# A change to a kernel

A Trainium2 kernel in raw Bass. Each change is traced through the code before it is run; then its result is given, and at the end why.

## The inputs

From the reference program:

~~~python
D_MODEL = 1024
BATCH = 1
SEQ = 256
DEPTH = 1
CHUNK = 64
EPS = 1e-6
A_HEADS = 8
A_DK = 128
A_DV = 128
A_QK = A_HEADS * A_DK
A_V = A_HEADS * A_DV
CONV_W = 4
CONV_CH = 2 * A_QK + A_V
B_HEADS = 8
B_DK = 128
B_DV = 128
B_K = B_HEADS * B_DK
B_V = B_HEADS * B_DV
IN_SPLITS = (A_QK, A_QK, A_V, A_HEADS, A_HEADS, A_V, B_K, B_V, B_K, B_V, D_MODEL, D_MODEL)
IN_WIDTH = 3 * A_QK + 2 * A_V + 2 * A_HEADS + 2 * B_K + 2 * B_V + 2 * D_MODEL
N_KEYS = 128
N_EXPERTS = N_KEYS * N_KEYS
P_HEADS = 8
P_DKEY = 256
P_DHALF = P_DKEY // 2
P_TOPK = 16
P_TOKEN_BLOCK = 128
DEPTH_2 = 2
N_MIXERS = 2
N_POOL_LAYERS = (DEPTH_2 + 1) // 2
N_ATTN_LAYERS = DEPTH_2 // 2
ALPHA = (2.0 * DEPTH_2) ** 0.25
BETA = (8.0 * DEPTH_2) ** -0.25
LN_EPS = 1e-5
POOL_WINDOWS = (2, 4, 8, 16)
N_GROUPS = len(POOL_WINDOWS)
GROUP_W = D_MODEL // N_GROUPS
HEAD_DIM = 64
N_HEADS = D_MODEL // (2 * HEAD_DIM)
V_DIM = 2 * HEAD_DIM
D_ATTN = N_HEADS * V_DIM
Q_BLOCK = 128
NUM_BUCKETS = 32
def setup_inputs(seed=0):
    out = dict(first_inputs(seed))
    for name, value in second_inputs(seed + 1).items():
        if name != "x":
            out[name + "_2"] = value
    return out
def setup_inputs(seed=0):
    import zlib
    import numpy as np
    out = dict(_drawn_inputs(seed))
    spreads = {}
    factors = {'a_onorm': 3.794,
     'b_lower_bound': 4.545,
     'b_onorm': 3.921,
     'final_norm': 2.739,
     'pool_scale_2': 8.0,
     'subln_g_2': 8.0}
    for name, (base, spread) in spreads.items():
        noise = np.random.default_rng([zlib.crc32(name.encode()), seed]).standard_normal(out[name].shape)
        drawn = base * np.exp(spread * noise) if base else spread * noise
        out[name] = jnp.asarray(drawn.astype(out[name].dtype))
    for name, factor in factors.items():
        out[name] = (out[name] * factor).astype(out[name].dtype)
    return out
~~~

## The kernel

This version passes the check below. Parts that the changes do not touch are left out, as marked.

~~~python
from contextlib import ExitStack
import numpy as np
import concourse.bass as bass
from concourse import mybir
F32 = mybir.dt.float32
I32 = mybir.dt.int32
U32 = mybir.dt.uint32
ALU = mybir.AluOpType
ACT = mybir.ActivationFunctionType
AX_X = mybir.AxisListType.X
P = 128
D = 1024
T = 256
TILES = T // P
KC = D // P
# ... lines 16 to 21 left out
TOPK = 16
P_HEADS = 8
SLOTS = P_HEADS * TOPK
D_FF = 2816
FF_T = D_FF // P
# ... lines 27 to 36 left out
HALF = 512
FF_PANELS = FF_T // 2
# ... lines 39 to 46 left out
PLAN = [("conv", _n["conv"])]
# ... lines 48 to 53 left out
def first_of(plan):
    first, total = {}, 0
    for name, n in plan:
        first[name] = total
        total += n
    return first, total
FIRST, N_PANELS = first_of(PLAN)
IN_WALL, WALL_PANELS = first_of(WEIGHTS)
COUNT = dict(PLAN)
WALL_AT = [IN_WALL[x.split(".")[0]] + q for x, n in PLAN for q in range(n)]
# ... lines 64 to 96 left out
GATE_A, Q_A, K_A, V_A, F_B, I_B, Q_B, GATE_B, MIX_A, MIX_B = range(PARTS)
# ... lines 98 to 108 left out
class Signal:
    def __init__(self, ctx, nc, name):
        self.sem = ctx.enter_context(nc.semaphore(name))
        self.base = 0
    def count(self, n):
        return self.sem, self.base + n
class Chain:
    def __init__(self, ctx, nc, name):
        self.sem = ctx.enter_context(nc.semaphore(name))
        self.n, self.turn = 0, 0
    def next(self):
        self.n += 1
        return self.sem
    def made(self, behind=0):
        return self.sem, self.turn + (self.n - behind)
# ... lines 124 to 145 left out
class Core:
    def __init__(self, nc, ctx, dram):
        self.nc, self.dram = nc, dram
        self.sb = lambda name, shape, dt=F32: ctx.enter_context(nc.sbuf_tensor(name, shape, dt))
        self.panels = self.sb("panels", [P, 2, PANEL])
# ... lines 151 to 153 left out
        self.xT = self.sb("xT", [P, KC, T])
# ... lines 155 to 157 left out
        self.ps = ctx.enter_context(nc.psum_tensor("ps", [P, 8, HALF], F32))
        sig = lambda name: Signal(ctx, nc, name)
        self.panel_loaded = [sig("panel_loaded0"), sig("panel_loaded1")]
        self.half_done = sig("half_done")
        self.panel_done = sig("panel_done")
        self.bank_read = [sig(f"bank_read{b}") for b in range(4)]
        self.bank_uses = [1] * 4
        self.pair_full = [sig("pair_full0"), sig("pair_full1")]
        self.pair_read = [sig("pair_read0"), sig("pair_read1")]
        for p in self.pair_read:
            p.base = 1
        self.turned = sig("turned")
        self.loaded, self.consts_loaded = sig("loaded"), sig("consts_loaded")
        self.stored = sig("stored")
        self.x_loaded = sig("x_loaded")
# ... lines 173 to 178 stand in the diff
        self.flags, self.risen = {}, {}
        self.uses_at = {}
        self.row_sums = self.sb("row_sums", [P, TILES, 2])
        self.named, self.raised = {}, {}
        self.act_chain = Chain(ctx, nc, "act_chain")
        self.dve_chain = Chain(ctx, nc, "dve_chain")
        self.w_bt = self.sb("w_bt", [P, KC, 16])
        self.w_conv = self.sb("w_conv", [P, 3 * HEADS, CONV_W])
        self.bt = self.sb("bt", [P, 32])
        self.ctx = ctx
    def next(self, name):
        if name not in self.named:
            self.named[name] = Signal(self.ctx, self.nc, name)
        self.raised[name] = self.raised.get(name, 0) + 1
        return self.named[name].sem
# ... lines 194 to 204 left out
    def at(self, name, m=0, n=1):
        return self.flag(name), PER_TILE.get(name, 1) * m + n
# ... lines 207 to 214 left out
        for at, row in ((NORM_G, f"ln_{name[:-1]}_g{name[-1]}"), (NORM_B, f"ln_{name[:-1]}_b{name[-1]}")):
# ... lines 216 to 218 left out
    def area(self, at, *shape):
        n = int(np.prod(shape))
        v = self.main[:, at:at + n]
        if len(shape) == 2:
            return v.rearrange("p (a b) -> p a b", a=shape[0])
        if len(shape) == 3:
            return v.rearrange("p (a b c) -> p a b c", a=shape[0], b=shape[1])
        return v
    def part(self, m, n):
        return self.area(PARTS * D * m + D * n, HEADS, P)
    def row(self, m, n):
        return self.area(PARTS * D * m + D * n, D)
    def stream(self, sp, name, less=0):
        first, n = FIRST[name] + 2, min(COUNT[name], N_PANELS - FIRST[name] - 2) - less
        wall = self.dram["wall"]
        at = WALL_AT[first:first + max(n, 0)]
        if n // 2 > 1 and at == list(range(at[0], at[0] + n)):
            pair = wall[at[0]:at[0] + n // 2 * 2].rearrange("(g s) p n -> g s p n", s=2)
            with sp.Fori(0, n // 2) as i:
                for par in range(2):
                    slot = (first + par) % 2
                    sp.wait_ge(self.panel_done.sem, 2 * i + (first + par - 1))
                    sp.dma_start(self.panels[:, slot, :], pair[i, par])\
                      .then_inc(self.panel_loaded[slot].sem, 16)
            loaded = n // 2 * 2
        else:
            loaded = 0
        for q in range(loaded, n):
# ... lines 247 to 252 stand in the diff
            sp.dma_start(self.panels[:, at % 2, :], self.dram["wall"][WALL_AT[at]])\
              .then_inc(self.panel_loaded[at % 2].sem, 16)
    def wait_panel(self, pe, name, i, par):
        first = FIRST[name]
        slot = (first + par) % 2
        pe.wait_ge(self.panel_loaded[slot].sem, 16 * i + 16 * ((first + par) // 2 + 1))
        return slot
    def panel_of(self, pe, name, q):
        return self.wait_panel(pe, name, q // 2, q % 2)
    def products(self, pe, name, actT, channel_major):
        first = FIRST[name]
        base = list(self.bank_uses)
        def body(i, par):
            slot = self.wait_panel(pe, name, i, par)
            w = self.panels[:, slot, :].rearrange("p (k n) -> p k n", k=KC)
            for j in range(2):
                bank = 2 * slot + j
                pe.wait_ge(self.bank_read[bank].sem, i + base[bank])
# ... lines 271 to 280 left out
                mm.then_inc((self.half_done if j == 0 else self.panel_done).sem, 1)
# ... lines 282 to 284 left out
        first = FIRST[name]
# ... lines 286 to 288 left out
    def product_beside(self, pe, m, n):
# ... lines 290 to 292 left out
        else:
# ... lines 294 to 296 left out
            pe.wait_ge(self.bank_read[bank].sem, self.bank_uses[bank])
# ... lines 298 to 301 left out
            mm.then_inc((self.half_done if j == 0 else self.panel_done).sem, 1)
        self.uses_at[name] = list(self.bank_uses)
    def read_beside(self, act, m, n):
        name, q, j = BESIDE[m][n]
        bank = 2 * ((FIRST[name] + q) % 2)
        x = name.split(".")[0]
        if x in EARLY:
            act.wait_ge(self.panel_done.sem, FIRST[name] + q + 1)
        else:
            done = self.half_done if j == 0 else self.panel_done
            bank += j
            act.wait_ge(done.sem, (HALF_AT[name] if j == 0 else FIRST[name]) + q + 1)
        if x == "b_q":
            ins = act.activation(self.part(m, Q_B)[:, 4 * q:4 * q + 4, :],
                                 self.ps[:, bank, :].rearrange("p (k t) -> p k t", k=4), ACT.Silu)
        else:
# ... lines 318 to 322 left out
            ins = act.activation(self.row(j, at)[:, q * HALF:(q + 1) * HALF], self.ps[:, bank, :], func)
        ins.then_inc(self.bank_read[bank].sem, 1)
    def product_of_tile(self, pe, name, q, actT, channel_major):
        slot = self.wait_panel(pe, name, q // 2, q % 2)
        w = self.panels[:, slot, :].rearrange("p (k n) -> p k n", k=KC)
        bank = 2 * slot
        pe.wait_ge(self.bank_read[bank].sem, self.bank_uses[bank])
# ... lines 330 to 339 left out
        mm.then_inc(self.panel_done.sem, 1)
# ... lines 341 to 343 left out
    def evacuate(self, eng, name, read, halves=(0, 1)):
        first = FIRST[name]
        def body(i, par):
            slot = (first + par) % 2
            for j in halves:
# ... lines 349 to 351 left out
                read(i, par, j, 2 * slot + j).then_inc(self.bank_read[2 * slot + j].sem, 1)
        pairs(eng, COUNT[name], body)
def turn(c, pe, src):
    for n in range(4):
        pe.wait_ge(c.bank_read[n].sem, c.bank_uses[n])
# ... lines 357 to 363 left out
def turn_tile(c, pe, src):
    for n in (0, 2):
        pe.wait_ge(c.bank_read[n].sem, c.bank_uses[n])
# ... lines 367 to 371 left out
def read_turned_tile(c, act, dst, nth):
    for n in (0, 2):
        act.wait_ge(*c.turned.count(2 * nth + n // 2 + 1))
        act.activation(dst[:, 2 * n:2 * n + 4, :], c.ps[:, n, :].rearrange("p (k t) -> p k t", k=4),
                       ACT.Copy).then_inc(c.bank_read[n].sem, 1)
def wait_turned_tile_read(c, pe):
    for n in (0, 2):
        pe.wait_ge(c.bank_read[n].sem, c.bank_uses[n])
def read_turned(c, eng, dst, nth):
    for n in range(4):
        eng.wait_ge(*c.turned.count(4 * nth + n + 1))
        out = dst[:, 2 * n:2 * n + 2, :].rearrange("p k t -> p (k t)")
        eng.activation(out, c.ps[:, n, :], ACT.Copy).then_inc(c.bank_read[n].sem, 1)
def wait_turned_read(c, pe):
    for n in range(4):
        pe.wait_ge(c.bank_read[n].sem, c.bank_uses[n])
def rms_norm(c, first=False):
# ... lines 389 to 395 left out
    with nc.Block() as block:
        @block.sync
        def _(sp):
            if first:
                for m in range(TILES):
                    sp.dma_start(c.x[:, m, :], c.dram["x"][m]).then_inc(c.x_loaded.sem, 16)
                sp.dma_start(g, c.dram["norm1"]).then_inc(c.loaded.sem, 16)
                sp.dma_start(c.mat("ident"), c.dram["mats"][:, MAT["ident"], :]).then_inc(c.loaded.sem, 16)
                sp.dma_start(c.w_conv[:, :, :], c.dram["w_conv"]).then_inc(c.loaded.sem, 16)
                sp.dma_start(c.w_bt[:, :, :], c.dram["w_bt"]).then_inc(c.loaded.sem, 16)
                for n in range(2):
                    sp.dma_start(c.panels[:, n, :], c.dram["wall"][n]).then_inc(c.panel_loaded[n].sem, 16)
# ... lines 408 to 415 left out
        def _(act):
            if first:
                for n in range(4):
                    act.sem_inc(c.bank_read[n].sem, 1)
# ... lines 420 to 422 left out
            for m in range(TILES):
                act.activation(squared[:, m, :], c.x[:, m, :], ACT.Square,
                               accum_out=squares[:, m:m + 1]).then_inc(c.next("square"), 1)
            act.wait_ge(*c.count("variance"))
            act.activation(root, variance, ACT.Sqrt).then_inc(c.next("root"), 1)
# ... lines 428 to 430 left out
        def _(dve):
            dve.wait_ge(*c.count("square", TILES))
            dve.tensor_scalar(variance, squares, 1.0 / D, EPS, ALU.mult, ALU.add).then_inc(c.next("variance"), 1)
            dve.wait_ge(*c.count("root"))
            dve.reciprocal(scale, root).then_inc(c.dve_chain.next(), 1)
            dve.wait_ge(*c.dve_chain.made())
# ... lines 437 to 440 left out
            for m in range(TILES):
                dve.scalar_tensor_tensor(out=out[:, m, :], in0=c.x[:, m, :], scalar=scale[:, m:m + 1],
                                         in1=g, op0=ALU.mult, op1=ALU.mult).then_inc(c.next("normed"), 1)
# ... lines 444 to 454 left out
class Project:
    def __init__(self, c):
        self.raw = c.area(SCRATCH, 3 * HEADS, T + 4)
        self.main = c.main[:, 0:SCRATCH].rearrange("p (m n t) -> p m n t", m=TILES, t=P)
        self.bt = c.ps[:, 4, 0:32]
# ... lines 460 to 477 left out
def project_scalar(c, act):
    t = Project(c)
    act.wait_ge(*c.at("zeros"))
    def silu(n):
        act.wait_ge(*c.at("conv", 0, n + 1))
        x = t.main[:, :, HEADS * (Q_A + n):HEADS * (Q_A + n + 1), :]
        act.activation(x, x, ACT.Silu).then_inc(c.act_chain.next(), 1)
    for q in range(COUNT["conv"]):
        for j in range(2):
            bank = 2 * ((FIRST["conv"] + q) % 2) + j
            if j == 0:
                act.wait_ge(c.half_done.sem, HALF_AT["conv"] + q + 1)
            else:
                act.wait_ge(c.panel_done.sem, FIRST["conv"] + q + 1)
            act.activation(t.raw[:, 4 * q + 2 * j:4 * q + 2 * j + 2, 3:3 + T],
                           c.ps[:, bank, :].rearrange("p (k t) -> p k t", k=2),
                           ACT.Copy).then_inc(c.bank_read[bank].sem, 1)
# ... lines 495 to 497 left out
    act.activation(c.bt[:, :], t.bt, ACT.Copy).then_inc(c.up("bt"), 1)
    silu(2)
    act.wait_ge(*c.act_chain.made())
    act.wait_ge(*c.consts_loaded.count(16 * 8))
def project_vector(c, dve):
    t = Project(c)
    dve.memset(t.raw[:, :, 0:3], 0.0).then_inc(c.up("zeros"), 1)
    for q in range(COUNT["conv"]):
        for j in range(2):
            bank = 2 * ((FIRST["conv"] + q) % 2) + j
            dve.wait_ge(c.bank_read[bank].sem, c.conv_uses[bank] + q // 2 + 1)
            at = 4 * q + 2 * j
            for tap in range(CONV_W):
                for k in range(2):
# ... lines 512 to 514 left out
                    if tap == 0:
                        ins = dve.tensor_scalar(out, src, w, None, ALU.mult)
                    else:
                        dve.wait_ge(*c.dve_chain.made(behind=1))
                        ins = dve.scalar_tensor_tensor(out=out, in0=src, scalar=w, in1=out,
                                                       op0=ALU.mult, op1=ALU.add)
                    ins.then_inc(c.dve_chain.next(), 1)
        if q % 2:
            dve.wait_ge(*c.dve_chain.made())
# ... lines 524 to 526 left out
class Units:
    def __init__(self, c, names):
        self.c, self.names = c, list(names)
        self.at = {x: i for i, x in enumerate(self.names)}
        assert len(self.at) == len(self.names)
        self.n = 0
# ... lines 533 to 562 left out
def gated_norm_vector(c, dve, of, m, o, gate, which, stat, squared):
    def step(ins):
        ins.then_inc(c.dve_chain.next(), 1)
        dve.wait_ge(*c.dve_chain.made())
# ... lines 567 to 574 left out
    dve.tensor_tensor(gate, gate, along(stat[:, 24:32], DH), ALU.mult).then_inc(c.up(f"{of}_done"), 1)
# ... lines 576 to 588 left out
class Experts:
    def __init__(self, c, ctx):
        nc = c.nc
        self.c = c
        self.diags = [c.row(0, DIAGS)[:, P * n:P * (n + 1)] for n in range(DIAG_RING)]
        self.experts, self.gates, self.dots_at, self.weights = (
            c.area(KEPT + 256 * n, TILES, SLOTS) for n in range(4))
        sem = lambda name: ctx.enter_context(nc.semaphore(name))
        self.dotted, self.added, self.summed = sem("row_dotted"), sem("row_added"), sem("row_summed")
        self.gelu_made, self.weight_made, self.diag_made = sem("gelu_made"), sem("weight_made"), sem("diag_made")
        flat = c.panels.rearrange("p s n -> p (s n)")
        in_panels = [flat[:, UV * n:UV * (n + 1)] for n in range(4)]
        in_tile0 = [c.area(UV * n, UV) for n in range(4)]
        in_tile1 = [c.area(PARTS * D + D + UV * n, UV) for n in range(3)]
        in_scratch = [c.area(SCRATCH + UV * n, UV) for n in range(6)]
        self.bufs = in_panels + in_tile0 + in_tile1 + in_scratch
        self.row_in = [sem(f"row_in{n}") for n in range(len(self.bufs))]
        self.panel_bufs, end = range(4), 2 * SLOTS
        self.spans = {n: [(PANELS_FROM, PANELS_UNTIL), (SLOTS, end)] for n in self.panel_bufs}
        self.spans.update({n: [(CHOICE_FREE, end)] for n in range(4, 7)})
        self.spans.update({7: [(0, end)], 8: [(DELTA_FREE, end)], 9: [(PARTS_FROM, end)], 10: [(PARTS_FROM, end)]})
        self.spans.update({n: [] for n in range(11, 14)})
        self.spans.update({14: [(0, end)], 15: [(0, end)], 16: [(0, end)]})
        self.place()
        self.at_engine = {"pool": 0, "dve": 0, "act": 0, "pe": 0}
# ... lines 614 to 616 left out
        self.buf_of, self.before, self.turn = [], [], []
# ... lines 618 to 635 left out
    def gpsimd(self, pool):
        for r in range(2 * SLOTS):
# ... lines 638 to 642 left out
            if r in (PANELS_FROM, SLOTS):
                last = "b_q.1" if r == PANELS_FROM else "w_pq.1"
                pool.wait_ge(self.c.panel_done.sem, FIRST[last] + COUNT[last])
# ... lines 646 to 670 left out
    def add(self, dve, r):
# ... lines 672 to 675 left out
        if q == 0:
            dve.wait_ge(self.c.panel_done.sem, FIRST[f"w_pq.{m}"] + COUNT[f"w_pq.{m}"])
            ins = dve.tensor_scalar(y, v, self.weights[:, m, q:q + 1], None, ALU.mult)
        else:
            dve.wait_ge(self.added, r // ADD_EVERY)
            ins = dve.scalar_tensor_tensor(out=y, in0=v, scalar=self.weights[:, m, q:q + 1], in1=y,
                                           op0=ALU.mult, op1=ALU.add)
        ins.then_inc(self.added, 1)
# ... lines 684 to 716 left out
    def sum(self, pe, r):
        m, q = divmod(r, SLOTS)
        v = self.bufs[self.buf_of[r]][:, D:UV]
        banks = [1 - m, 3 - m]
# ... lines 721 to 724 left out
        for half, b in enumerate(banks):
# ... lines 726 to 737 left out
        for half in range(2):
# ... lines 739 to 753 left out
class Delta:
    def __init__(self, c, m):
        slot = lambda n: c.area(SCRATCH + D * n, HEADS, P)
        self.gate, self.qT, self.kT, self.vT = (c.part(m, a) for a in (GATE_A, Q_A, K_A, V_A))
        self.k_t, self.g_run, self.decay, self.N, self.a_qk, self.X, self.Y, self.PX, self.N_l = (
            slot(n) for n in range(9))
        self.squares, self.roots = (self.N, self.a_qk), (self.X, self.Y)
        self.b_diag, self.kb, self.wT, self.u, self.o = self.N_l, self.g_run, self.decay, self.X, self.X
        self.v_t = self.v_new = self.vT
        self.q_dec, self.e_cols, self.k_dec = self.qT, self.PX, self.k_t
        self.S = slot(STATE_A)
        sm = c.small
        self.beta, self.z, self.z_abs, self.lnp, self.g = (
            sm[:, 16 * n:16 * n + 16].rearrange("p (m h) -> p m h", m=TILES) for n in range(5))
        self.neg_a, self.a_log, self.dt_bias = sm[:, 80:88], c.small[:, A_LOG:A_LOG + 8], c.small[:, A_LOG + 8:A_LOG + 16]
        self.e_g, self.bg = sm[:, 96:128], sm[:, 160:168]
        self.stat = sm[:, 176 + 32 * m:208 + 32 * m]
        self.un = lambda name: f"delta{m}.{name}"
# ... lines 772 to 834 left out
    def step(ins):
        ins.then_inc(c.dve_chain.next(), 1)
        dve.wait_ge(*c.dve_chain.made())
# ... lines 838 to 843 left out
        step(dve.scalar_tensor_tensor(out=t.g, in0=t.z, scalar=0.0, in1=t.lnp, op0=ALU.max, op1=ALU.add))
        dve.wait_ge(*c.at("exp_a"))
        step(dve.scalar_tensor_tensor(out=t.g, in0=t.g, scalar=-1.0, in1=spread(t.neg_a, TILES),
                                      op0=ALU.mult, op1=ALU.mult))
# ... lines 848 to 932 left out
    ones, ident, after = c.mat("ones"), c.mat("ident"), c.mat("after")
# ... lines 934 to 966 left out
        mm = pe.matmul(un.view(name("g_rows"), 2)[:, 0, 8 * n:8 * n + 8], c.mat(mat),
                       t.g[:, m, :], start=True, stop=True)
# ... lines 969 to 1026 left out
class Hgrn:
    def __init__(self, c, m):
        self.gate, self.f, self.v, self.qT = (c.part(m, a) for a in (GATE_B, F_B, I_B, Q_B))
        slot = lambda n: c.area(SCRATCH + D * n, HEADS, P)
        if m == 0:
            slots = [slot(9), slot(10), slot(11)] + [c.part(0, a) for a in (Q_A, K_A, V_A)]
        else:
            slots = [slot(n) for n in range(6)]
        self.both, self.a_qk, self.log_f, self.k_t, self.kT, self.span = slots
        self.lb, self.lb1 = c.part(1, I_B), c.part(1, Q_B)
        self.e_b, self.q_dec, self.k_dec, self.o, self.squared = (
            self.span, self.both, self.kT, self.log_f, self.a_qk)
        self.S = slot(STATE_B)
        self.stat = c.small[:, 304 + 32 * m:336 + 32 * m]
        self.un = lambda name: f"hgrn{m}.{name}"
# ... lines 1042 to 1050 left out
    act.activation(t.k_t, t.f, ACT.Copy, scale=-1.0, bias=1.0).then_inc(c.up("k_b"), 1)
# ... lines 1052 to 1083 left out
    def step(ins):
        ins.then_inc(c.dve_chain.next(), 1)
        dve.wait_ge(*c.dve_chain.made())
# ... lines 1087 to 1152 left out
        mm = pe.transpose(un.view(name("k_t"))[:, h, :], t.k_t[:, h, :], c.mat("ident"))
# ... lines 1154 to 1171 left out
        mm = pe.matmul(un.view(name("to_end"), 2)[:, b, :], c.mat("after"),
                       flat(t.log_f)[:, b * HALF:(b + 1) * HALF], start=True, stop=True)
# ... lines 1174 to 1192 left out
class Tile:
    def __init__(self, c, m):
        base = SCRATCH if m else 0
        slot = lambda n, *shape: c.area(base + D * n, *shape)
        self.o_a, self.o_b, self.g_a, self.g_b = (c.row(m, a) for a in (GATE_A, GATE_B, MIX_A, MIX_B))
        self.aT, self.bT, self.mixT = (slot(n, KC, P) for n in (1, 2, 3))
        self.norm_row, self.squared = slot(4, D), slot(5, D)
        self.h2, self.x = c.row(m, H2), c.x[:, m, :]
        self.h2T = c.xT[:, :, m * P:(m + 1) * P]
        self.stat = c.small[:, 400 + 4 * m:404 + 4 * m]
        at = lambda n, *shape: c.area(base + 512 * n, *shape)
        self.qT = [at(n, 4, P) for n in (0, 1)]
        self.scores = [at(n, 4, N_KEYS) for n in (2, 3)]
        self.keys = slot(2, 2 * P_HEADS, N_KEYS)
        self.left, self.cand = at(8, 4, N_KEYS), at(9, 2, TOPK * TOPK)
        self.cand_left, self.hot = at(10, 2, TOPK * TOPK), at(8, 2, TOPK, TOPK)
        tops = base + 512 * 11
        self.top, self.best = c.area(tops, 4, TOPK), c.area(tops + 128, 2, TOPK)
        self.top_at, self.best_at = c.area(tops + 64, 4, TOPK), c.area(tops + 160, 2, TOPK)
        self.half_at = [c.area(tops + 192 + 32 * n, 2, TOPK) for n in range(2)]
        self.named = [c.area(tops + 256 + 32 * n, 2, TOPK) for n in range(2)]
        self.top_key = c.area(tops + 320, 4, TOPK)
        self.iota, self.total = c.small[:, IOTA:IOTA + TOPK], c.small[:, 408 + 8 * m:416 + 8 * m]
        self.experts = c.area(KEPT, TILES, SLOTS)[:, m]
        self.gates = c.area(KEPT + 256, TILES, P_HEADS, TOPK)[:, m]
        self.first = FIRST[f"branch_a.{m}"]
        self.names = [f"{x}.{m}" for x in ("branch_a", "branch_b", "w_out")]
        self.pq = f"w_pq.{m}"
        self.un = lambda name: f"choose{m}.{name}"
    def scores_of(self, g):
        first, n = GROUPS[g]
        return self.scores[first // 2 % 2][:, 2 * (first % 2):2 * (first % 2) + 2 * n, :]
def tile_tensor(c, m, pe):
# ... lines 1226 to 1252 left out
    def project(j, half=None):
        name, bank = t.pq, 2 * ((FIRST[t.pq] + j) % 2)
# ... lines 1255 to 1269 left out
    def score(g):
# ... lines 1271 to 1273 left out
        first, n = GROUPS[g]
        bank, uses = pq_at[first // 2]
# ... lines 1276 to 1322 left out
    def project(j, half=None):
        bank = 2 * ((FIRST[t.pq] + j) % 2)
# ... lines 1325 to 1347 left out
    for g, (first, n) in enumerate(GROUPS):
# ... lines 1349 to 1360 left out
def tile_vector(c, m, dve):
    t, un, chain = Tile(c, m), c.un, c.dve_chain
    def step(ins):
        ins.then_inc(chain.next(), 1)
        dve.wait_ge(*chain.made())
    yield "turn_a"
    yield "turn_b"
    for n, gate in enumerate((t.g_a, t.g_b)):
# ... lines 1369 to 1382 left out
        bank = 2 * ((t.first + q) % 2)
        at = c.x[:, m, q * HALF:(q + 1) * HALF]
# ... lines 1385 to 1397 left out
        at = at.bitcast(U32)
# ... lines 1399 to 1413 left out
    for g, (first, n) in enumerate(GROUPS):
# ... lines 1415 to 1418 left out
        shape = [P, n, TOPK, TOPK]
# ... lines 1420 to 1422 left out
        gates, total = t.gates[:, first:first + n, :], t.total[:, first:first + n]
# ... lines 1424 to 1436 left out
        for x, half in zip(half_at, halves):
# ... lines 1438 to 1446 left out
        step(dve.scalar_tensor_tensor(out=named[0], in0=named[0], scalar=float(N_KEYS), in1=named[1],
                                      op0=ALU.mult, op1=ALU.add))
# ... lines 1449 to 1454 left out
        dve.tensor_tensor(gates, gates, along(total, TOPK), ALU.mult).then_inc(c.up("gates_made"), 1)
# ... lines 1456 to 1464 left out
def mixers_sync(c, sp):
    for m in range(TILES):
# ... lines 1467 to 1474 left out
        sp.dma_start(t.norm_row, c.dram["rows"][ROW["norm2"]]).then_inc(c.norm_row_loaded.sem, 16)
        for name in t.names:
            c.stream(sp, name)
        sp.wait_ge(c.panel_done.sem, FIRST[t.pq])
        sp.dma_start(t.keys, c.dram["sub_keys"]).then_inc(c.keys_loaded.sem, 16)
        c.stream(sp, t.pq, less=2 * m)
# ... lines 1481 to 1730 left out
class Second:
    def __init__(self, c, m):
        slot = lambda n, *shape: c.area(D * n, *(shape or (D,)))
        self.x = c.x[:, m, :]
        self.xT = c.xT[:, :, m * P:(m + 1) * P]
        self.final_row = slot(10)
        self.mats = [slot(17, len(WINDOWS), T), slot(19)[:, 0:512].rearrange("p (g t) -> p g t", g=len(WINDOWS))]
        self.pool_w = slot(32, 2 * len(WINDOWS), 2 * P)
        self.pool_scale = slot(20)
        self.normed = slot(23) if m == 0 else self.x
        self.first = slot(23)
        self.pooled = slot(24 if m == 0 else 13, KC, P)
        self.mixed = slot(25 if m == 0 else 14)
        self.centred, self.squared = (slot(8), slot(24)) if m == 0 else (slot(15), slot(14))
        self.rows = [(slot(a), slot(a + 1)) for a in (21, 11, 21, 11)]
        self.stat = c.small[:, 440 + 16 * m:456 + 16 * m]
        self.banks = c.ps[:, 4 + 2 * m:6 + 2 * m, :].rearrange("p b n -> p (b n)")
        self.sums = c.row_sums[:, m, :]
def pool_scalar(c, m, act):
# ... lines 1750 to 1756 left out
    act.activation(t.pooled.rearrange("p k t -> p (k t)"), c.ps[:, 4:6, :].rearrange("p b n -> p (b n)"),
                   ACT.Copy).then_inc(c.up("pooled_read"), 1)
# ... lines 1759 to 1761 left out
def pool_vector(c, m, dve):
    t = Second(c, m)
    def step(ins):
        ins.then_inc(c.dve_chain.next(), 1)
        dve.wait_ge(*c.dve_chain.made())
    dve.wait_ge(*c.at("y_squares", m))
    dve.tensor_scalar(t.stat[:, 1:2], t.stat[:, 0:1], 1.0 / D, EPS, ALU.mult, ALU.add).then_inc(c.up("y_mean"), 1)
# ... lines 1769 to 1778 left out
    step(dve.scalar_tensor_tensor(out=t.x, in0=t.normed, scalar=ALPHA, in1=t.mixed,
                                  op0=ALU.mult, op1=ALU.add, accum_out=t.sums[:, 0:1]))
# ... lines 1781 to 1792 left out
        mm = pe.matmul(out, t.first[:, n * P:(n + 1) * P], t.mats[0][:, n // 2, m * P:(m + 1) * P],
                       start=True, stop=(m == 0))
# ... lines 1795 to 1806 left out
def norm_scalar(c, idx, m, act):
# ... lines 1808 to 1814 left out
    if idx < 3:
        act.wait_ge(*c.at("x_turned", n))
        act.activation(t.xT, t.banks.rearrange("p (k t) -> p k t", k=KC), ACT.Copy).then_inc(c.up("xT_read"), 1)
    yield "turn"
def norm_vector(c, idx, m, dve, parts=1):
# ... lines 1820 to 1822 left out
    if parts == 2:
        dve.tensor_tensor(t.sums[:, 0:1], t.sums[:, 0:1], t.sums[:, 1:2], ALU.add).then_inc(c.dve_chain.next(), 1)
        dve.wait_ge(*c.dve_chain.made())
# ... lines 1826 to 1828 left out
    dve.scalar_tensor_tensor(out=t.centred, in0=t.x, scalar=neg_mean, in1=g,
                             op0=ALU.add, op1=ALU.mult).then_inc(c.dve_chain.next(), 1)
    dve.wait_ge(*c.at("ln_squares", n))
    dve.tensor_scalar(variance, squares, 1.0 / D, LN_EPS, ALU.mult, ALU.add).then_inc(c.up("ln_variance"), 1)
    dve.wait_ge(*c.at("ln_root", n))
    dve.reciprocal(scale, root).then_inc(c.dve_chain.next(), 1)
    dve.wait_ge(*c.dve_chain.made())
    dve.scalar_tensor_tensor(out=t.x, in0=t.centred, scalar=scale, in1=b,
                             op0=ALU.mult, op1=ALU.add).then_inc(c.up("ln_done"), 1)
# ... lines 1838 to 1851 left out
def products_by_tile(c, pe, name, panels, m, channel_major):
    for q in panels:
        slot = c.panel_of(pe, name, q)
        w = c.panels[:, slot, :].rearrange("p (k n) -> p k n", k=KC)
        for j in range(2):
# ... lines 1857 to 1859 left out
            if m == 0 or not channel_major:
                pe.wait_ge(c.bank_read[bank].sem, c.bank_uses[bank])
# ... lines 1862 to 1868 left out
            else:
                for k in range(KC):
                    mm = pe.matmul(c.ps[:, bank, :], c.xT[:, k, m * P:(m + 1) * P], w[:, k, :],
                                   start=(k == 0), stop=(k == KC - 1))
            if m == 1 or not channel_major:
                mm.then_inc((c.half_done if j == 0 else c.panel_done).sem, 1)
def products_of_both(c, pe, name, panels):
    for q in panels:
        slot = c.panel_of(pe, name, q)
        w = c.panels[:, slot, :].rearrange("p (k n) -> p k n", k=KC)
        for j in range(2):
            bank = 2 * slot + j
            pe.wait_ge(c.bank_read[bank].sem, c.bank_uses[bank])
            c.bank_uses[bank] += 1
            for t in range(2):
                for k in range(KC):
                    at = (2 * j + t) * P
                    mm = pe.matmul(c.ps[:, bank, t * T:(t + 1) * T], w[:, k, at:at + P], c.xT[:, k, :],
                                   start=(k == 0), stop=(k == KC - 1))
            mm.then_inc((c.half_done if j == 0 else c.panel_done).sem, 1)
def wait_product(c, eng, name, q, j):
    if j == 0:
        eng.wait_ge(c.half_done.sem, HALF_AT[name] + q + 1)
# ... lines 1892 to 1902 stand in the diff
            mm = pe.matmul(c.ps[:, 4 + 2 * m + half, :], hidden[:, n, m * P:(m + 1) * P],
                           w[:, n % 4, half * HALF:(half + 1) * HALF], start=(n == 0), stop=(n == FF_T - 1))
        return mm
# ... lines 1906 to 1913 stand in the diff
            slot = c.panel_of(pe, down, n // 4)
        wait_hidden(n)
        for m in range(TILES):
            mm = add(n, m, slot)
        if n % 4 == 3:
            mm.then_inc(c.panel_done.sem, 1)
    slots = []
    for m in range(TILES):
        for n in range(last, FF_T):
            if m == 0:
                if n % 4 == 0:
                    slots.append(c.panel_of(pe, down, n // 4))
                wait_hidden(n)
            mm = add(n, m, slots[(n - last) // 4])
            if m == 1 and n == last + 3:
                mm.then_inc(c.panel_done.sem, 1)
        if m == 0:
            mm.then_inc(c.up("down_done"), 1)
        else:
            mm.then_inc(c.panel_done.sem, 1)
# ... lines 1934 to 1951 stand in the diff
            dve.wait_ge(*c.at("down_done", i))
        else:
            dve.wait_ge(c.panel_done.sem, FIRST[down] + COUNT[down])
        dve.scalar_tensor_tensor(out=t.x, in0=t.x, scalar=ALPHA, in1=t.banks, op0=ALU.mult, op1=ALU.add,
                                 accum_out=t.sums[:, 0:1]).then_inc(c.dve_chain.next(), 1)
        dve.wait_ge(*c.dve_chain.made())
        all_of(norm_vector(c, 2 * i + 1, m, dve))
ATTENTION_UNITS = ["s0.0", "s0.1", "s1.0", "s1.1", "s1.2", "s1.3", "a0.0", "o0", "a1.0", "a1.1", "o1", "t0", "t1"]
class Attention:
    def __init__(self, c):
        slot = lambda n, *shape: c.area(D * n, *shape)
        self.qkT, self.v = slot(0, 2 * HEADS, T), slot(4, TILES, HEADS, DH)
        self.aT, self.o = slot(6, HEADS * TILES, P), slot(17, TILES, HEADS, DH)
        self.squared = slot(9, HEADS, DH)
        self.bias = slot(26, HEADS, T)
        self.s = [slot(28, 2 * HEADS, P), slot(30, 2 * HEADS, T)]
        at = D * 25
        self.lam_p, self.unseen = c.area(at, 4, HEAD_DIM), c.area(at + 256, P)
        self.lam_prod = c.area(at + 384, 2, HEAD_DIM)
        sm = c.small
        self.lam = sm[:, 32:36]
        self.stat = [sm[:, 64:96], sm[:, 144:176]]
        self.top, self.total = ([sm[:, at + 16 * m:at + 16 * m + 16] for m in range(TILES)] for at in (0, 96))
        self.un = lambda name: f"attention.{name}"
def attention_tensor(c, pe):
    t, un = Attention(c), c.un
    name = t.un
    for m in range(TILES):
        if m:
            all_of(norm_tensor(c, 1, m, pe))
        pe.wait_ge(*c.at("xT_read", 2 + m))
        products_by_tile(c, pe, "qk", (0,), m, True)
    products_of_both(c, pe, "qk", range(1, 4))
    for b in range(4):
        pe.wait_ge(c.bank_read[b].sem, c.bank_uses[b])
    def scores(m, n):
# ... lines 1988 to 1991 left out
        for k in range(per):
            h, half = divmod(n * per + k, 2)
# ... lines 1994 to 2007 left out
    for b in range(4):
        pe.wait_ge(c.bank_read[b].sem, c.bank_uses[b])
# ... lines 2010 to 2035 left out
def attention_scalar(c, act):
# ... lines 2037 to 2039 left out
    for q in range(COUNT["qk"]):
        for j in range(2):
            bank = wait_product(c, act, "qk", q, j)
            act.activation(t.qkT[:, 4 * q + 2 * j:4 * q + 2 * j + 2, :],
                           c.ps[:, bank, :].rearrange("p (k t) -> p k t", k=2),
                           ACT.Copy).then_inc(c.bank_read[bank].sem, 1)
    act.wait_ge(*c.at("lam_sums"))
    act.activation(t.lam[:, 2:4], t.lam[:, 0:2], ACT.Exp).then_inc(c.up("lam_exp"), 1)
    for m in range(TILES):
        act.wait_ge(*c.at("neg_top", m))
        for k in range(2 * HEADS):
            act.activation(t.s[m][:, k, :], t.s[m][:, k, :], ACT.Exp, bias=t.top[m][:, k:k + 1],
                           accum_out=t.total[m][:, k:k + 1]).then_inc(c.up("p"), 1)
        for j in range(2):
            bank = wait_product(c, act, "v", m, j)
            act.activation(flat(t.v[:, j, 4 * m:4 * m + 4, :]), c.ps[:, bank, :], ACT.Copy)\
               .then_inc(c.bank_read[bank].sem, 1)
    for m in range(TILES):
        for kt in range(m + 1):
            x = name(f"a{m}.{kt}")
            act.wait_ge(*un.full(x))
            act.activation(t.aT[:, kt * HEADS:(kt + 1) * HEADS, :], un.view(x), ACT.Copy).then_inc(un.freed(x), 1)
        x = name(f"o{m}")
        act.wait_ge(*un.full(x))
        act.activation(t.o[:, m], un.view(x), ACT.Copy).then_inc(un.freed(x), 1)
# ... lines 2065 to 2068 left out
    for m in range(TILES):
        x = name(f"t{m}")
        act.wait_ge(*un.full(x))
        act.activation(c.xT[:, :, m * P:(m + 1) * P], un.view(x), ACT.Copy).then_inc(un.freed(x), 1)
def attention_vector(c, dve):
    t, un = Attention(c), c.un
    name = t.un
    def step(ins):
        ins.then_inc(c.dve_chain.next(), 1)
        dve.wait_ge(*c.dve_chain.made())
# ... lines 2079 to 2082 left out
    both = t.lam_p.rearrange("p (a b) n -> p a b n", b=2)
    step(dve.tensor_tensor(t.lam_prod, both[:, :, 0, :], both[:, :, 1, :], ALU.mult))
    dve.tensor_reduce(t.lam[:, 0:2], t.lam_prod, AX_X, ALU.add).then_inc(c.up("lam_sums"), 1)
# ... lines 2086 to 2088 left out
    for m in range(TILES):
        keys, per = P * (m + 1), 8 // (m + 1)
        for n in range(2 * HEADS // per):
# ... lines 2092 to 2094 left out
            for k in range(per // 2):
                h = n * per // 2 + k
                ins = dve.scalar_tensor_tensor(
                    out=t.s[m][:, 2 * h:2 * h + 2, :], in0=out[:, :, k, :], scalar=HEAD_DIM ** -0.5,
                    in1=spread(t.bias[:, h, T - keys:T], 2), op0=ALU.mult, op1=ALU.add)
            ins.then_inc(un.freed(x), 1)
# ... lines 2101 to 2104 left out
    for m in range(TILES):
# ... lines 2106 to 2111 left out
        dve.tensor_tensor(by_head[:, :, 0, :], by_head[:, :, 0, :], by_head[:, :, 1, :],
                          ALU.add).then_inc(c.up("a"), 1)
    for m in range(TILES):
# ... lines 2115 to 2117 left out
        dve.tensor_scalar(stat[:, 8:16], stat[:, 0:8], 1.0 / DH, LN_EPS, ALU.mult, ALU.add).then_inc(c.up("o_mean"), 1)
# ... lines 2119 to 2122 left out
    for m in range(TILES):
        for q in range(COUNT["w_o"]):
            bank = wait_product(c, dve, "w_o", q, m)
            at = c.x[:, m, q * HALF:(q + 1) * HALF]
            dve.scalar_tensor_tensor(out=at, in0=at, scalar=ALPHA, in1=c.ps[:, bank, :], op0=ALU.mult,
                                     op1=ALU.add, accum_out=c.row_sums[:, m, q:q + 1])\
               .then_inc(c.bank_read[bank].sem, 1)
        for q in range(COUNT["w_o"]):
            bank = 2 * ((FIRST["w_o"] + q) % 2) + m
            dve.wait_ge(c.bank_read[bank].sem, c.uses_at["w_o"][bank])
        all_of(norm_vector(c, 2, m, dve, parts=2))
def second_tensor(c, pe):
    pe.wait_ge(*c.at("sum_read", 1, 2))
    c.uses_at["ff0"] = list(c.bank_uses)
    pe.wait_ge(*c.at("xT_read", 0))
    pool = pool_tensor(c, 1, pe)
    walk([("pool1", "mixed")], {"pool1": pool})
    products_by_tile(c, pe, "ff0", (0, 1), 0, True)
# ... lines 2141 to 2147 stand in the diff
    all_of(norm_tensor(c, 2, 0, pe))
    c.uses_at["ff1"] = list(c.bank_uses)
    for m in range(TILES):
        if m:
# ... lines 2152 to 2158 stand in the diff
    for m in range(TILES):
        all_of(norm_scalar(c, 1, m, act))
    attention_scalar(c, act)
    for m in range(TILES):
        all_of(norm_scalar(c, 2, m, act))
    feed_scalar(c, 1, act)
    for m in range(TILES):
        all_of(norm_scalar(c, 3, m, act))
def second_vector(c, dve):
    all_of(pool_vector(c, 1, dve))
    feed_vector(c, 0, dve)
    attention_vector(c, dve)
    feed_vector(c, 1, dve)
def second_early_sync(c, sp):
# ... lines 2173 to 2175 left out
    sp.dma_start(t.final_row, c.dram["rows"][ROW["final_norm"]]).then_inc(c.final_loaded.sem, 16)
    for dst, src in ((t.mats[0], c.dram["pool_m"][:, 0]), (t.mats[1], c.dram["pool_m"][:, 1, :, P:T]),
# ... lines 2178 to 2180 left out
    sp.dma_start(t.pool_scale, c.dram["rows"][ROW["pool_scale"]]).then_inc(c.pool_loaded.sem, 16)
    ln_rows_sync(c, sp, 0)
def ln_rows_sync(c, sp, idx):
    name = LN_ROWS[idx]
    if idx >= 2:
        sp.wait_ge(*c.at("ln_done", 2 * (idx - 2) + 1))
    for dst, kind in zip(Second(c, 0).rows[idx], "gb"):
        sp.dma_start(dst, c.dram["rows"][ROW[f"ln_{name[:-1]}_{kind}{name[-1]}"]])\
          .then_inc(c.ln_rows_loaded.sem, 16)
def second_sync(c, sp, out):
    rows, t = c.experts, Attention(c)
    for r in rows.last_in_panels:
        rows.wait_used(sp, r)
    c.restart(sp, "ff0")
    sp.wait_ge(*c.at("sum_read", 1, 2))
    sp.wait_ge(*c.at("ln_mean", 0))
    ln_rows_sync(c, sp, 1)
# ... lines 2198 to 2210 stand in the diff
        sp.dma_start(out[m], c.x[:, m, :]).then_inc(c.stored.sem, 16)
    sp.wait_ge(*c.stored.count(16 * TILES))
def build(nc, dram, out):
    with ExitStack() as ctx:
        c = Core(nc, ctx, dram)
        c.experts = Experts(c, ctx)
        rms_norm(c, first=True)
        mixers(c, out)
def panel_columns(w):
    k, n = w.shape
    return w.reshape(k // P, P, n // HALF, HALF).transpose(2, 1, 0, 3).reshape(n // HALF, P, PANEL)
def laid_out(inputs):
    a = {n: np.asarray(v) for n, v in inputs.items()}
    w_in = a["w_in"][0]
    at = np.cumsum([0, D, D, D, HEADS, HEADS, D, D, D, D, D, D, D])
    q, k, v, beta, alpha, a_gate, b_f, b_i, b_q, b_gate, g_a, g_b = (slice(x, y) for x, y in zip(at[:-1], at[1:]))
    wall = [panel_columns(w_in[:, s]) for s in (q, k, v, a_gate, b_f, b_i, b_q, b_gate, g_a, g_b)]
    wall += [panel_columns(a[n][0]) for n in ("w_branch_a", "w_branch_b", "w_out", "w_pq")]
    def feed_forward(i):
        gate, up, down = (a[n][i] for n in ("w_gate_2", "w_up_2", "w_down_2"))
        both = np.stack([gate.reshape(D, FF_PANELS, 256), up.reshape(D, FF_PANELS, 256)], 2)
# ... lines 2232 to 2238 left out
    wall = np.concatenate(wall, 0)
# ... lines 2240 to 2269 left out
def kernel(**inputs):
# ... lines 2271 to 2274 left out
    dram = {n: nc.dram_tensor("in_" + n, v.shape, mybir.dt.from_np(v.dtype), kind="ExternalInput").ap()
# ... lines 2276 to 2280 left out
~~~

## The check

Each version is built for the chip and then run in the instruction-level simulator with its race detector on. The run must end, and the outputs must be finite and agree with the reference within bounds. A version can fail by a data race, a semaphore race, a deadlock, NaN or inf, wrong values, a read of memory that it has not written, or a refusal by the build. The simulator fills memory that was never written with NaN and refuses most reads of bytes that still belong to an earlier tile.

## Change 1, to the kernel above

~~~diff
--- before.py
+++ after.py
@@ -173,6 +173,11 @@
         self.pool_loaded = sig("pool_loaded")
         self.ahead_loaded = sig("ahead_loaded")
         self.keys_loaded = sig("keys_loaded")
+        self.two_done, self.six_done, self.four_done = sig("two_done"), sig("six_done"), sig("four_done")
+        self.one_kept, self.totals_made = sig("one_kept"), sig("totals_made")
+        self.x_combined, self.w_combined = sig("x_combined"), sig("w_combined")
+        self.gates_summed, self.gates_opened = sig("gates_summed"), sig("gates_opened")
+        self.hidden_made = sig("hidden_made")
         self.final_loaded, self.ln_rows_loaded = sig("final_loaded"), sig("ln_rows_loaded")
         self.bias_loaded = sig("bias_loaded")
         self.norm_row_loaded = sig("norm_row_loaded")
@@ -247,6 +252,15 @@
             slot = (first + q) % 2
             sp.wait_ge(self.panel_done.sem, first + q - 1)
             sp.dma_start(self.panels[:, slot, :], wall[at[q]]).then_inc(self.panel_loaded[slot].sem, 16)
+    def stream_sevens(self, sp, name):
+        first, n = FIRST[name], min(COUNT[name], N_PANELS - FIRST[name] - 2)
+        for q in range(n):
+            slot = (first + q) % 2
+            sp.wait_ge(self.panel_done.sem, first + q + 1)
+            if (int(name[-1]), q) in NTH_SEVEN:
+                sp.wait_ge(self.w_combined.sem, 4 * NTH_SEVEN[int(name[-1]), q] + 4)
+            sp.dma_start(self.panels[:, slot, :], self.dram["wall"][WALL_AT[first + q + 2]])\
+              .then_inc(self.panel_loaded[slot].sem, 16)
     def restart(self, sp, name):
         for q in range(2):
             at = FIRST[name] + q
@@ -1892,11 +1906,116 @@
     else:
         eng.wait_ge(c.panel_done.sem, FIRST[name] + q + 1)
     return 2 * ((FIRST[name] + q) % 2) + j
-def feed_tensor(c, i, pe, split):
+SPLIT = (2, 1)
+SEVENS = [(i, q) for i in range(2) for q in range(SPLIT[i], FF_PANELS)]
+NTH_SEVEN = {x: n for n, x in enumerate(SEVENS)}
+class Seven:
+    def __init__(self, c, u):
+        slot = lambda n, *shape: c.area(D * n, *shape)
+        half = KC // 2
+        self.xT = [[c.xT[:, half * k:half * k + half, m * P:(m + 1) * P] for k in range(2)] for m in range(TILES)]
+        self.xs = {n: c.area(D * 17 + HALF * at, half, P) for at, n in enumerate((1, 2, 3, 4))}
+        self.ws = {n: slot(at, half, 2 * P) for at, n in zip(((28, 29, 30, 31), (7, 9, 16, 34))[u % 2], (1, 3, 2, 4))}
+        parts = c.area(D * 13, 4, 2, P)
+        self.one, self.total, self.with_five, self.with_seven = (parts[:, n] for n in range(4))
+        self.up = c.area(D * 15, 2, TILES, P)
+        self.gate = c.area(FF_T * T + HALF * (u % 2), 2, TILES, P)
+        i, q = SEVENS[u]
+        first = 4 * ((FF_PANELS - 1 - q) % 2)
+        banks = c.ps[:, first:first + 4, :].rearrange("p b (h k t) -> p b h k t", h=2, k=2)
+        self.products = {n: banks[:, at // 2, at % 2] for at, n in enumerate((1, 2, 3, 5, 7, 6, 4))}
+    def of_panel(self, c, slot):
+        w = c.panels[:, slot, :].rearrange("p (k n) -> p k n", k=KC)
+        half = KC // 2
+        return [[w[:, half * k:half * k + half, 2 * P * n:2 * P * (n + 1)] for n in range(2)] for k in range(2)]
+def seven_tensor(c, i, q, pe):
+    u = NTH_SEVEN[i, q]
+    t, slot = Seven(c, u), c.panel_of(pe, f"ff{i}", q)
+    (b11, b12), (b21, b22) = t.of_panel(c, slot)
+    (a11, a12), (a21, a22) = t.xT
+    def product(n, a, b):
+        for j in range(2):
+            for k in range(KC // 2):
+                mm = pe.matmul(t.products[n][:, j, :], b[:, k, j * P:(j + 1) * P], a[:, k, :],
+                               start=(k == 0), stop=(k == KC // 2 - 1))
+        return mm
+    if q < SPLIT[i] + 2:
+        for bank in range(4):
+            pe.wait_ge(c.bank_read[bank].sem, c.bank_uses[bank])
+    else:
+        pe.wait_ge(c.hidden_made.sem, u - 1)
+    product(1, a11, b11).then_inc(c.half_done.sem, 1)
+    product(2, a12, b21).then_inc(c.two_done.sem, 1)
+    pe.wait_ge(c.x_combined.sem, i + 1)
+    product(3, t.xs[4], b22).then_inc(c.panel_done.sem, 1)
+    pe.wait_ge(c.w_combined.sem, 4 * u + 1)
+    product(5, t.xs[1], t.ws[1])
+    pe.wait_ge(c.w_combined.sem, 4 * u + 2)
+    product(7, t.xs[3], t.ws[3])
+    pe.wait_ge(c.w_combined.sem, 4 * u + 3)
+    product(6, t.xs[2], t.ws[2]).then_inc(c.six_done.sem, 1)
+    pe.wait_ge(c.w_combined.sem, 4 * u + 4)
+    product(4, a22, t.ws[4]).then_inc(c.four_done.sem, 1)
+def seven_scalar(c, i, q, act):
+    u = NTH_SEVEN[i, q]
+    t = Seven(c, u)
+    wait_product(c, act, f"ff{i}", q, 0)
+    if u:
+        act.wait_ge(c.totals_made.sem, u)
+    act.activation(t.one, t.products[1], ACT.Copy).then_inc(c.one_kept.sem, 1)
+    act.wait_ge(c.gates_summed.sem, u + 1)
+    act.activation(t.gate, t.gate, ACT.Silu).then_inc(c.gates_opened.sem, 1)
+def combine_x(c, i, dve):
+    t = Seven(c, 0)
+    (a11, a12), (a21, a22) = t.xT
+    def step(ins):
+        ins.then_inc(c.dve_chain.next(), 1)
+        dve.wait_ge(*c.dve_chain.made())
+    dve.wait_ge(*c.at("xT_read", 4 * i + 1))
+    step(dve.tensor_tensor(t.xs[1], a21, a22, ALU.add))
+    step(dve.tensor_tensor(t.xs[2], t.xs[1], a11, ALU.subtract))
+    dve.tensor_tensor(t.xs[4], a12, t.xs[2], ALU.subtract)
+    dve.tensor_tensor(t.xs[3], a11, a21, ALU.subtract).then_inc(c.x_combined.sem, 1)
+def combine_panel(c, i, q, dve):
+    u = NTH_SEVEN[i, q]
+    t, slot = Seven(c, u), c.panel_of(dve, f"ff{i}", q)
+    (b11, b12), (b21, b22) = t.of_panel(c, slot)
+    if u >= 2:
+        dve.wait_ge(c.four_done.sem, u - 1)
+    dve.tensor_tensor(t.ws[1], b12, b11, ALU.subtract).then_inc(c.w_combined.sem, 1)
+    dve.tensor_tensor(t.ws[3], b22, b12, ALU.subtract).then_inc(c.w_combined.sem, 1)
+    dve.wait_ge(c.w_combined.sem, 4 * u + 1)
+    dve.tensor_tensor(t.ws[2], b22, t.ws[1], ALU.subtract).then_inc(c.w_combined.sem, 1)
+    dve.wait_ge(c.w_combined.sem, 4 * u + 3)
+    dve.tensor_tensor(t.ws[4], t.ws[2], b21, ALU.subtract).then_inc(c.w_combined.sem, 1)
+def seven_vector(c, i, q, dve):
+    u = NTH_SEVEN[i, q]
+    t = Seven(c, u)
+    p = t.products
+    out = c.area(0, FF_T, TILES, P)[:, 2 * q:2 * q + 2]
+    def step(ins):
+        ins.then_inc(c.dve_chain.next(), 1)
+        dve.wait_ge(*c.dve_chain.made())
+    dve.wait_ge(c.one_kept.sem, u + 1)
+    dve.wait_ge(c.two_done.sem, u + 1)
+    dve.tensor_tensor(t.gate[:, :, 0, :], p[2], t.one, ALU.add).then_inc(c.dve_chain.next(), 1)
+    dve.wait_ge(c.six_done.sem, u + 1)
+    step(dve.tensor_tensor(t.total, p[6], t.one, ALU.add))
+    dve.tensor_tensor(t.with_seven, p[7], t.total, ALU.add).then_inc(c.dve_chain.next(), 1)
+    step(dve.tensor_tensor(t.with_five, p[5], t.total, ALU.add))
+    dve.tensor_tensor(t.up[:, :, 0, :], p[3], t.with_five, ALU.add)
+    dve.tensor_tensor(t.up[:, :, 1, :], p[7], t.with_five, ALU.add).then_inc(c.totals_made.sem, 1)
+    dve.wait_ge(c.four_done.sem, u + 1)
+    dve.tensor_tensor(t.gate[:, :, 1, :], t.with_seven, p[4], ALU.subtract).then_inc(c.gates_summed.sem, 1)
+    dve.wait_ge(c.gates_opened.sem, u + 1)
+    dve.wait_ge(c.totals_made.sem, u + 1)
+    dve.tensor_tensor(out, t.gate, t.up, ALU.mult).then_inc(c.hidden_made.sem, 1)
+def feed_tensor(c, i, pe):
     up, down = f"ff{i}", f"down{i}"
     first, uses = FIRST[up], c.uses_at[up]
     hidden = c.area(0, FF_T, T)
-    products_of_both(c, pe, up, range(split, FF_PANELS))
+    for q in range(SPLIT[i], FF_PANELS):
+        seven_tensor(c, i, q, pe)
     def add(n, m, slot):
         w = c.panels[:, slot, :].rearrange("p (k n) -> p k n", k=4)
         for half in range(2):
@@ -1906,8 +2025,11 @@
     def wait_hidden(n):
         if n % 2 == 0:
             q = n // 2
-            b = 2 * ((first + q) % 2) + 1
-            pe.wait_ge(c.bank_read[b].sem, uses[b] + q // 2 + 1)
+            if q < SPLIT[i]:
+                b = 2 * ((first + q) % 2) + 1
+                pe.wait_ge(c.bank_read[b].sem, uses[b] + q // 2 + 1)
+            else:
+                pe.wait_ge(c.hidden_made.sem, NTH_SEVEN[i, q] + 1)
     last = FF_T // 4 * 4 - 4
     for n in range(last):
         if n % 4 == 0:
@@ -1934,18 +2056,29 @@
 def feed_scalar(c, i, act):
     up, uses = f"ff{i}", c.uses_at[f"ff{i}"]
     silu = c.area(FF_T * T, 2, HALF)
-    for q in range(FF_PANELS):
+    for q in range(SPLIT[i]):
         bank = wait_product(c, act, up, q, 0)
         act.wait_ge(c.bank_read[bank + 1].sem, uses[bank + 1] + q // 2)
         act.activation(silu[:, bank // 2, :], c.ps[:, bank, :], ACT.Silu).then_inc(c.bank_read[bank].sem, 1)
+    for q in range(SPLIT[i], FF_PANELS):
+        seven_scalar(c, i, q, act)
 def feed_vector(c, i, dve):
     up, down, uses = f"ff{i}", f"down{i}", c.uses_at[f"ff{i}"]
     hidden, silu = c.area(0, FF_T, T), c.area(FF_T * T, 2, HALF)
-    for q in range(FF_PANELS):
+    combine_x(c, i, dve)
+    if SPLIT[i] == 1:
+        combine_panel(c, i, 1, dve)
+    for q in range(SPLIT[i]):
         bank = wait_product(c, dve, up, q, 1)
         dve.wait_ge(c.bank_read[bank - 1].sem, uses[bank - 1] + q // 2 + 1)
         out = hidden[:, 2 * q:2 * q + 2, :].rearrange("p k t -> p (k t)")
         dve.tensor_tensor(out, silu[:, bank // 2, :], c.ps[:, bank, :], ALU.mult).then_inc(c.bank_read[bank].sem, 1)
+    if SPLIT[i] > 1:
+        combine_panel(c, i, SPLIT[i], dve)
+    for q in range(SPLIT[i], FF_PANELS):
+        if q + 1 < FF_PANELS:
+            combine_panel(c, i, q + 1, dve)
+        seven_vector(c, i, q, dve)
     for m in range(TILES):
         t = Second(c, m)
         if m == 0:
@@ -2141,7 +2274,7 @@
     all_of(pool)
     pe.wait_ge(*c.at("xT_read", 1))
     products_by_tile(c, pe, "ff0", (0, 1), 1, True)
-    feed_tensor(c, 0, pe, 2)
+    feed_tensor(c, 0, pe)
     all_of(norm_tensor(c, 1, 0, pe))
     attention_tensor(c, pe)
     c.uses_at["w_o"] = list(c.bank_uses)
@@ -2152,7 +2285,7 @@
             all_of(norm_tensor(c, 2, m, pe))
         pe.wait_ge(*c.at("xT_read", 4 + m))
         products_by_tile(c, pe, "ff1", (0,), m, True)
-    feed_tensor(c, 1, pe, 1)
+    feed_tensor(c, 1, pe)
 def second_scalar(c, act):
     all_of(pool_scalar(c, 1, act))
     feed_scalar(c, 0, act)
@@ -2198,13 +2331,13 @@
     sp.dma_start(t.bias, c.dram["rel_bias"]).then_inc(c.bias_loaded.sem, 16)
     sp.dma_start(t.unseen, c.dram["not_seen"]).then_inc(c.bias_loaded.sem, 16)
     sp.dma_start(t.lam_p, c.dram["lam_p"]).then_inc(c.bias_loaded.sem, 16)
-    c.stream(sp, "ff0")
+    c.stream_sevens(sp, "ff0")
     c.stream(sp, "down0")
     ln_rows_sync(c, sp, 2)
     for name in ("qk", "v", "w_o"):
         c.stream(sp, name)
     ln_rows_sync(c, sp, 3)
-    c.stream(sp, "ff1")
+    c.stream_sevens(sp, "ff1")
     c.stream(sp, "down1")
     for m in range(TILES):
         sp.wait_ge(*c.at("ln_done", 6 + m))
~~~

### Trace

1. The diff, hunk by hunk.
- Core gains ten semaphores (`two_done` through `hidden_made`).
- `stream_sevens` gates each panel load on `panel_done` and, for a seven, on `w_combined`.
- `Seven`, `seven_*` and `combine_*` are new. They use main slots 17-18 (`xs`), 28-31 or 7/9/16/34 (`ws`), 13 (`parts`), 15 (`up`), the old silu area (`gate`), and four PSUM banks from `first`.
- `feed_tensor` runs sevens in place of `products_of_both`.
- `wait_hidden` now splits between `bank_read` and `hidden_made`.
- `feed_scalar` and `feed_vector` keep only q < `SPLIT[i]` on the old path.
- Calls of `feed_tensor` lose an argument, and ff0/ff1 stream through `stream_sevens`.

2. Algebra. xs1 = a21+a22, xs2 = xs1-a11, xs3 = a11-a21, xs4 = a12-xs2. ws1 = b12-b11, ws2 = b22-ws1, ws3 = b22-b12, ws4 = ws2-b21. The outputs are C11 = p1+p2, C12 = p1+p6+p5+p3, C22 = p1+p6+p5+p7 and C21 = p1+p6+p7-p4. Expanding gives Winograd's form of the 2x2 product. Column half 0 is gate and half 1 is up, and `gate[:, :, m, :]` indexes the token tile. The values close.

3. Shapes. `ws[n]` is [P, 4, 256] = 1024 floats, one slot. Each `xs` is [P, 4, 128] = 512, so four fill slots 17 and 18. `parts` is 4*2*128 = 1024. A product is [P, 2, 128], 256 columns, so two share a bank. Every DVE instruction takes at most one PSUM input (`p[2]` with `t.one`, `t.with_seven` with `p[4]`), which the Trainium skill's PSUM page requires. All operands start at partition 0.

4. Panel streaming. ff0 has `FF_PANELS` = 22//2 = 11 panels. At q=0 `stream_sevens` waits `panel_done` >= first+1 and loads panel 2 of ff0. At q=9 it waits first+10 and w_combined >= 4*7+4 = 32, then loads down0 panel 0. At q=10 it waits 36 and loads down0 panel 1. Product 3 increments `panel_done`, but products 5, 7, 6 and 4 read only `ws`. Products 1 and 2 come before 3 on the in-order PE. The overwritten slot therefore has no reader left.

5. Could DVE and PE deadlock? For i=0, DVE does combine_x, evacuates q=0 and 1, combines q=2 (u=0), combines q=3 (u=1), then runs seven_vector(2). combine u=2 waits four_done >= 1, which needs PE u=0 product 4, with w_combined 4 already made. PE at u=2 waits hidden_made >= 1, given by seven_vector u=0, which runs before combine u=3. For i=1, combine q=1 (u=9) waits four_done >= 8, long passed. Last trip u=18: PE waits hidden_made >= 17. No cycle appears.

6. Same-engine reads on DVE. `ws[2]` waits 4u+1 after ws1, and ws4 waits 4u+3 after ws2. `with_five` is made in a `step` after `total`, and `up` is read after totals_made >= u+1. The first `up` write has no increment but precedes the counted one on the same FIFO. ACT overwrites `one` for u+1 only after totals_made >= u+1, past both DVE reads of it. These close.

7. Is a bank shared between a writer and a reader at once? Take u=0, q=2: first = 4*((10-2)%2) = 0. Index 0 is p1 and index 1 is p2, both with at//2 = 0, so both lie in bank 0, columns 0-255 and 256-511. PE issues `product(1, a11, b11).then_inc(c.half_done.sem, 1)` and then at once `product(2, a12, b21)`, with no wait between. ACT does `wait_product(c, act, f"ff{i}", q, 0)`, which is that half_done, and then `act.activation(t.one, t.products[1], ACT.Copy)`. ACT thus reads bank 0 on all quadrants while PE's eight matmuls of product 2 write bank 0. `one_kept` is waited on only by DVE. The Trainium skill's PSUM page says that TensorE writing and ScalarE reading one bank and quadrant collide even at disjoint columns. The old path put the halves in separate banks (`2 * slot + j`). This is an unordered same-bank access on every seven.

8. Do other pairs within a seven collide? Bank first+1 holds p3 and p5, and DVE reads them after six_done, past both. Bank first+2 holds p7 and p6, both finished by six_done. Bank first+3 holds p4 alone. p2 is read after two_done, and DVE also waits one_kept, so ACT and DVE do not meet in bank first. Only p1/p2 is open inside a seven.

9. Reuse of banks between sevens. q=4 (u=2) writes banks 0-3 after hidden_made >= 1, which is u=0 complete. q=3 in ff0 writes banks 4-7, whose earlier norm contents were read by ACT before PE waited `xT_read` 1. i=1, q=1 gets banks 4-7 after `xT_read` 5, and q=2 takes banks 0-3 after the `bank_read` waits. These hold.

10. What follows the last seven? q=10 has first = 0 and q=9 has first = 4, so q=9's products sit in banks 4-7. The down products write `c.ps[:, 4 + 2 * m + half, :]`, that is banks 4-7 too. The question is whether PE waits for DVE to finish reading q=9.
- ff0: q=10 is u=8, and PE waits hidden_made >= 7, which is sevens u=0..6, q=2..8. q=9 (u=7) is not covered.
- PE's w_combined waits of 33 to 36 come from combine_panel(10), and `feed_vector` issues that before `seven_vector(c, i, 9, dve)`. They say nothing of DVE's q=9 reads.
- panel_of(down0, 0) needs the load of step 4, which hangs on `panel_done` and w_combined >= 32.
- wait_hidden(0) has q=0 < SPLIT and waits only on an old `bank_read`.

Then add(0, 0) writes all 512 columns of bank 4 with start=True. Meanwhile DVE may still have to read `p[2]` in bank 4 and p5, p3 in bank 5, with p6, p7 and p4 in banks 6 and 7 overwritten by m=1. The first wait covering u=7 is wait_hidden(18), far too late. The bytes really overlap, so this stands even where disjoint columns would be tolerated.

11. The same happens in ff1: q=10 is u=18, it waits 17, and q=9 is u=17, needing 18.

12. SBUF reuse. `xs` overlays `mats[0]` in slot 17, and combine_x waits `xT_read` 1, after the pool product. `gate` overlays `silu`; DVE's reads of `silu` increment `bank_read`, PE waits for those counts before product 1 of the first sevens, and DVE waits for `two_done` before it writes `gate`. Some writers of slots 7, 9, 16 and 34 are in omitted lines and are not judged.

13. Weighing. Step 7 is met first, in the first seven, with no ordering between PE's write and ACT's read of one bank. Step 10 is a byte-level conflict between PE's down products and DVE's reads of q=9, unordered in both layers. Both are the same class. Algebra, counts and progress look sound, so the forecast is that the race detector reports a PSUM conflict before any value comparison.

Verdict before the run: it fails with a data race (chance of passing: 5 in 100).

### Result

The version failed with a data race.

~~~text
PsumBankConflict: PSUM bank conflict (core 0): Activation READ(ps) and the earlier PE WRITE(ps) both use PSUM bank 0, partitions 0-31, and nothing orders them: the earlier instruction is PE instruction #2408 and engine Activation is only synchronized with PE instructions through #2400.
Prior Instruction I-3011 :  PE Matmult out=[dt.float32@ps_set+384:[[4096, 128], [1, 128]]] in=[dt.float32@xT_set+1792:[[2048, 128], [1, 128]], dt.float32@panels_set+3712:[[8192, 128], [1, 128]]] start_tensor_calc=False stop_tensor_calc=True tile_size=(128, 128) tile_position=(0, 0)  update:S[two_done]++1
Current Instruction I-7851 : ACT Activation wait:S[half_done]>=17 out=[dt.float32@main_set+13312:[[35840, 128], [1, 256]]] in=[dt.float32@ps_set:[[4096, 128], [1, 256]], 0, 1, 0] func=ActivationFunctionType.Copy  update:S[one_kept]++1
~~~

## Trying a fix

Step 7 found this: `half_done` >= 17 synchronizes Activation through PE #2400, product 1's last matmul. The write at `ps`+384 is #2408, product 2's last, in bank 0. ACT must wait on `two_done`. Step 10's unordered down products are mended as well.

~~~diff
--- before.py
+++ after.py
@@ -1961,4 +1961,5 @@
     t = Seven(c, u)
     wait_product(c, act, f"ff{i}", q, 0)
+    act.wait_ge(c.two_done.sem, u + 1)
     if u:
         act.wait_ge(c.totals_made.sem, u)
@@ -2017,4 +2018,5 @@
     for q in range(SPLIT[i], FF_PANELS):
         seven_tensor(c, i, q, pe)
+    pe.wait_ge(c.hidden_made.sem, NTH_SEVEN[i, FF_PANELS - 2] + 1)
     def add(n, m, slot):
         w = c.panels[:, slot, :].rearrange("p (k n) -> p k n", k=4)
~~~

`two_done` >= u + 1 puts both writers of bank `first` ahead of ACT's read. The wait for 8 in ff0 and 17 + 1 in ff1 puts the reads of q=9 ahead of the down products in banks 4-7. DVE needs no down product to reach those counts, so no cycle arises. The risk left is the new use of slots 7, 9, 16, 34 and of banks 4-7, whose earlier users are partly left out. Chance of passing: 77 in 100.

The patched version passed the check.

The pass shows that the two waits together order every conflict the detector looks for, without a deadlock; neither was run alone, and nothing was run on a chip. The patch cures the fault. It gives up the overlap of ACT's copy with product 2, and of the first down products with DVE's reads of q=9. The kept `half_done` wait and DVE's `two_done` wait are now redundant. Moving the `half_done` increment to product 2 in place of `two_done`, with the `two_done` waits dropped, would also serve.

## Why change 1 failed

The deciding rule is the bank rule of the Trainium skill's PSUM page: two engines may not use one bank and quadrant unordered, even at disjoint columns. Before the change, `bank = 2 * slot + j` kept each half in its own bank.

By the same page a chip would be harmed: if the accesses overlap, it raises `PSUM_COLLISION` and the reader gets mostly wrong data.

The trace in hindsight. Step 7 decided it, with the right bank, signals and pair.

Recounted: 9 + 10 = 19 sevens, u = 0 to 18; the `w_combined` waits for u=8 are 33 to 36.

Step 10's second fault, the down products overwriting banks 4-7 while DVE may still read q=9, follows from the code, but the failing run never reached it. The patched version orders it with a wait on `hidden_made` for 8 in ff0 and 18 in ff1. No run had the first cure without that wait, so no message confirms this fault.

The pass supports the algebra of step 2 and the progress argued in step 5 in the simulator. Steps 9 and 12 rested partly on left-out lines about earlier readers and writers; the pass reported no conflict there.

To carry over. When matmul outputs are packed two to a PSUM bank, check that the signal a reader on another engine waits for comes after every matmul into that bank and quadrant that could still be running, not just after the columns it reads, or that the later matmul waits for the read. When banks alternate, also check that the next user waits for the readers of the last round that used its own banks, which may be the round before the latest one.
